# A change to a kernel

A Trainium2 kernel in Tile. Each change is traced through the code before it is run; then its result is given, and at the end why.

## The inputs

From the reference program:

~~~python
D_MODEL = 1024
BATCH = 1
SEQ = 256
DEPTH = 2
DEC_BATCH = 8
DEC_SEQ = 1
PAST_LEN = 256
PAGE_SIZE = 128
HEAD_DIM = 64
D_SB = D_MODEL // 2
D_RWKV = D_MODEL // 2
N_HEADS_SB = D_SB // HEAD_DIM
N_HEADS_RWKV = D_RWKV // HEAD_DIM
RANK_DECAY = D_MODEL // 16
RANK_ICLR = D_MODEL // 16
RANK_GATE = D_MODEL // 8
SB_COLS = 3 * D_SB
RWKV_SPLITS = [D_RWKV, 2 * D_RWKV, 3 * D_RWKV, 3 * D_RWKV + RANK_DECAY, 3 * D_RWKV + RANK_DECAY + RANK_ICLR]
RWKV_COLS = 3 * D_RWKV + RANK_DECAY + RANK_ICLR + RANK_GATE
IN_COLS = SB_COLS + RWKV_COLS
Q_BLOCK = 128
SB_BIAS_LO = -7.0
SB_BIAS_HI = -4.0
S5_GROUP = 16
S5_GROUPS = D_MODEL // S5_GROUP
S5_STATE = 64
D_FF = ((8 * D_MODEL // 3 + 127) // 128) * 128
N_EVEN = (DEPTH + 1) // 2
N_ODD = DEPTH // 2
DN_ALPHA = (2.0 * DEPTH) ** 0.25
DN_BETA = (8.0 * DEPTH) ** -0.25
LN_EPS = 1e-5
GN_EPS = 64e-5
kernel_name = 'hybrid_sb_rwkv7_s5_macaron_deepnorm_step'
_first_inputs = setup_inputs
_narrow_inputs = setup_inputs
~~~

The reference program's inputs, by name, type and shape:

~~~text
x_prompt: float32 [1, 256, 1024]
x_sample: float32 [8, 1, 1024]
cache_k_sb: float32 [1, 20, 128, 8, 64]
cache_v_sb: float32 [1, 20, 128, 8, 64]
page_table: int32 [8, 2]
state_wkv: float32 [1, 8, 8, 64, 64]
state_shift: float32 [1, 8, 1792]
state_s5: float32 [1, 8, 64, 64, 2]
ln_g: float32 [2, 3, 1024]
ln_b: float32 [2, 3, 1024]
ffn1_wg: float32 [2, 1024, 2816]
ffn1_wu: float32 [2, 1024, 2816]
ffn1_wd: float32 [2, 2816, 1024]
ffn2_wg: float32 [2, 1024, 2816]
ffn2_wu: float32 [2, 1024, 2816]
ffn2_wd: float32 [2, 2816, 1024]
w_in_even: float32 [1, 1024, 3328]
w_out_even: float32 [1, 1024, 1024]
sb_bias: float32 [1, 8]
mu_shift: float32 [1, 1792]
w0: float32 [1, 512]
w_w2: float32 [1, 64, 512]
a0: float32 [1, 512]
w_a2: float32 [1, 64, 512]
w_g2: float32 [1, 128, 512]
k_k: float32 [1, 512]
k_a: float32 [1, 512]
r_k: float32 [1, 8, 64]
gn_g: float32 [1, 512]
gn_b: float32 [1, 512]
lam_re: float32 [1, 64, 64]
lam_im: float32 [1, 64, 64]
log_dt: float32 [1, 64]
b_re: float32 [1, 64, 64, 16]
b_im: float32 [1, 64, 64, 16]
c_re: float32 [1, 64, 16, 64]
c_im: float32 [1, 64, 16, 64]
d_skip: float32 [1, 1024]
w_glu_out: float32 [1, 1024, 1024]
w_glu_gate: float32 [1, 1024, 1024]
~~~

## The kernel

This version passes the check below. Parts that the changes do not touch are left out, as marked.

~~~python
import math
from contextlib import ExitStack, contextmanager
import numpy as np
import concourse.bass as bass
import concourse.tile as tile
from concourse import mybir
F32 = mybir.dt.float32
F32R = mybir.dt.float32r
BF16 = mybir.dt.bfloat16
I32 = mybir.dt.int32
AF = mybir.ActivationFunctionType
ALU = mybir.AluOpType
AX = mybir.AxisListType
PSUM = bass.MemoryType.PSUM
DRAM = bass.MemoryType.DRAM
NP = 256
NB = 8
NT = NP + NB
NO = NT + 2
D = 1024
KD = 8
# ... lines 22 to 39 left out
NVEC = 138
# ... lines 41 to 53 left out
NCST = C_CEN + 128
def constants():
    c = np.zeros((128, NCST), np.float32)
    p = np.arange(128)[:, None]
    f = np.arange(128)[None, :]
    c[:, C_ONES:C_ONES + 128] = 1.0 / D
    c[:, C_BONE:C_BONE + 128] = (p // 64 == f // 64)
    t = f % 64
    c[:, C_GRAM:C_GRAM + 128] = np.where(f < 64, t > p % 64, t >= p % 64)
    c[:, C_ID:C_ID + 128] = (p == f)
    c[:, C_TRI:C_TRI + 128] = -1.0 * (p >= f)
    half, b, h = p // 64, (p // 8) % 8, p % 8
    g, m, bb = f // 32, (f % 32) // 8, f % 8
    c[:, C_SEL:C_SEL + 128] = (g % 2 == half) & (b == bb) & (h == 2 * m + g // 2)
    c[:, C_ALL:C_ALL + 128] = -1.0
    for i in range(6):
        w = 2 ** i
        t = np.arange(64)[None, :]
        s = p % 64
        c[:, C_LVL + 64 * i:C_LVL + 64 * i + 64] = ((t // w) % 2 == 1) & (s // w == t // w - 1)
    c[:, C_SCAN:C_SCAN + NT] = 1.0
    c[:, C_SCAN:C_SCAN + NP:64] = 0.0
    c[:, C_SCAN + NP:C_SCAN + NT] = 0.0
    c[:, C_HEAD:C_HEAD + 8] = (p % 32 == np.arange(8)[None, :])
    f = np.arange(64)[None, :]
    c[:, C_DM:C_DM + 64] = (p % 64 == f)
    f = np.arange(128)[None, :]
    c[:, C_CEN:C_CEN + 128] = (p == f) - (p // 64 == f // 64) / 64.0
    return c
# ... lines 83 to 88 stand in the diff
        for k in range(KD):
            for m in range(G1):
                o += [(f + "_wg", layer, k, m), (f + "_wu", layer, k, m)]
    for m in range(G1 if first else 0, KF):
        o += [(f + "_wg", layer, k, m) for k in range(KD)]
# ... lines 94 to 102 left out
GG = 2
def odd_order():
    def glu(k, ms):
        return [(w, 0, k, m) for m in ms for w in ("w_glu_out", "w_glu_gate")]
    o = []
    for k in range(KD - 1):
        o += glu(k, range(GG))
    for k in range(KD - 1):
        o += glu(k, [GG])
    for k in range(KD - 1, KD):
        o += glu(k, range(GG + 1))
    for m in range(GG + 1, KD):
# ... lines 115 to 121 left out
    at, sizes = [0], [2, 4] + [2 * G1] * (KD - 1)
# ... lines 123 to 126 left out
BANKS = dict(A=2, B=3, C=1, D=2)
class Stream:
    def __init__(self, tc, dram, order, raw_p, w_p, ahead):
        self.tc, self.nc, self.dram, self.order = tc, tc.nc, dram, order
        self.raw_p, self.w_p, self.ahead = raw_p, w_p, ahead
        self.at = chunks(len(order))
# ... lines 133 to 137 left out
        self.tiles, self.raws = {}, []
        self.hold = False
        self.after = None
    def load(self, c):
# ... lines 142 to 144 left out
        with ExitStack() as e:
            if self.after:
                e.enter_context(self.tc.issue_after(self.after.ins))
            nc.sync.dma_start(out=raw[:, :w], in_=self.dram[c, :, :w])
        self.raws.append(raw)
    def split(self, c):
# ... lines 151 to 155 left out
        nc.scalar.copy(wh[:, :w], raw[:, :w])
        nc.vector.tensor_tensor(out=wl[:, :w], in0=raw[:, :w], in1=wh[:, :w], op=ALU.subtract)
        self.tiles[c] = (wh, wl)
    def take(self, key):
        assert self.order[self.pos] == key, (self.order[self.pos], key)
# ... lines 161 to 166 left out
        while self.next_split < min(c + 1 + SPLIT * (not self.hold), self.n):
# ... lines 168 to 174 left out
class Trunk:
    def __init__(self, ctx, tc, a, order):
# ... lines 177 to 183 left out
        self.dram = pool("dr", 1, space=DRAM)
        self.psum = pool("ps", 1, space=PSUM)
        self.ws = Stream(tc, a["w"], order, pool("raw", 3), pool("w", 4), 3)
        self.cst = self.const.tile([128, NCST], F32, name="cst")
        self.vec = self.const.tile([128, NVEC], F32, name="vec")
# ... lines 189 to 196 left out
        self.ones = self.cst[:, C_ONES:C_ONES + 128]
        self.ident = self.cst[:, C_ID:C_ID + 128]
    def load(self):
        nc, a = self.nc, self.a
        self.new_x()
        for k0, k1 in ((0, 1), (1, 2), (2, 4), (4, 8)):
            nc.scalar.dma_start(out=self.xn[:, k0:k1, :], in_=a["x"][:, k0:k1, :])
        nc.scalar.dma_start(out=self.vec, in_=a["vec"])
        nc.scalar.dma_start(out=self.cst, in_=a["cst"])
    def split_vec(self):
# ... lines 207 to 209 left out
        nc.vector.tensor_copy(self.gbh, self.vec[:, :96])
        nc.vector.tensor_tensor(out=self.gbl, in0=self.vec[:, :96], in1=self.gbh, op=ALU.subtract)
    def v(self, base, i=0):
        return self.vec[:, base + i:base + i + 1]
    def g(self, ln, k):
        return self.v(V_LN, (ln * KD + k) * 2)
    def b(self, ln, k):
        return self.v(V_LN, (ln * KD + k) * 2 + 1)
    def banks(self, **groups):
        self.groups = {tag: list(g) for tag, g in groups.items()}
    def ps(self, shape, name, tag="mm"):
        g = self.groups[tag].pop(0)
        self.groups[tag].append(g)
        t = self.psum.tile([128, 512], F32, tag=g, name=name, bufs=BANKS[g])
        n = int(np.prod(shape[1:]))
        t = t[:shape[0], :n]
        if len(shape) == 3:
            t = t.rearrange("p (a b) -> p a b", b=shape[2])
        elif len(shape) == 4:
            t = t.rearrange("p (a b c) -> p a b c", b=shape[2], c=shape[3])
        return t
    def block(self, ps, key, xh, xl, start, stop, full=False):
        wh, wl = self.ws.take(key)
        mm = self.nc.tensor.matmul
# ... lines 234 to 236 left out
        mm(ps, lhsT=wh, rhs=xh, start=start, stop=False)
        mm(ps, lhsT=wh, rhs=xl, start=False, stop=False)
# ... lines 239 to 248 left out
    def new_r(self, ln, raw=True, tmp=None, pool=False):
# ... lines 250 to 254 left out
        if raw:
            self.rh = self.xp.tile([128, KD, NO], F32R, tag="rh", name="rh")
            self.rl = self.xp.tile([128, KD, NO], F32R, tag="rl", name="rl")
            s = slice(ln * 16, ln * 16 + 16)
# ... lines 259 to 262 left out
    def put_r(self, ln, m, ps, base=None):
        nc = self.nc
        mm = nc.tensor.matmul
# ... lines 266 to 269 left out
        if m >= H:
            e = self.dk()
            if base is None:
                stt(out=e, in0=self.xn[:, m, :], scalar=ALPHA, in1=self.nmu, op0=ALU.mult, op1=ALU.add)
# ... lines 274 to 276 left out
        elif base is None:
            stt(out=r, in0=self.xn[:, m, :], scalar=ALPHA, in1=ps, op0=ALU.mult, op1=ALU.add)
# ... lines 279 to 282 left out
        if m == H - 1:
# ... lines 284 to 286 left out
            nc.scalar.activation(self.nmu, mu, AF.Copy, scale=-float(KD // H))
            nc.vector.scalar_tensor_tensor(out=self.acc, in0=self.nmu, scalar=float(H), in1=self.acc, op0=ALU.mult, op1=ALU.add)
        for k in () if m < H - 1 else range(H) if m < H else [m]:
# ... lines 290 to 292 left out
            if self.raw:
                last = [nc.scalar.activation(self.rh[:, k, :NT], d, AF.Copy, scale=self.g(ln, k))]
            t = self.sq if k == 0 else self.sp.tile([128, NT], F32, tag="fixt", name="sqk", bufs=3)
            last = [nc.scalar.activation(t, d, AF.Square)]
            if k == KD - 1:
                self.dl, self.var = self.ps([128, NT], "dl", "ms"), self.ps([128, NT], "var", "ms")
                for o, x, y in ((self.dl, self.acc, d), (self.var, self.sq, t)):
# ... lines 300 to 306 left out
            if self.raw:
                self.last_v = stt(out=self.rl[:, k, :NT], in0=d, scalar=self.g(ln, k), in1=self.rh[:, k, :NT],
                                  op0=ALU.mult, op1=ALU.subtract)
        return last
    def table(self, func, after):
        with self.tc.issue_after(after.ins):
            self.nc.scalar.activation(self.eps[:, 2:3], self.eps[:, 0:1], func)
    def stats(self):
# ... lines 315 to 317 left out
        nc.scalar.activation(d2, self.dl, AF.Square)
        self.rstd = self.xp.tile([128, NT], F32, tag="rstd", name="rstd")
        self.last_v = tt(out=self.rstd, in0=self.var, in1=d2, op=ALU.subtract)
        nc.scalar.activation(self.rstd, self.rstd, AF.Sqrt, bias=self.eps[:, 0:1])
        self.nmu = self.xp.tile([128, NT], F32, tag="mu", name="nmu")
        nc.scalar.activation(self.nmu, self.dl, AF.Copy, scale=-1.0)
        self.center(0, 1, nc.vector)
        nc.vector.reciprocal(out=self.rstd, in_=self.rstd)
# ... lines 326 to 332 stand in the diff
        mu = self.sp.tile([128, NT], F32, tag="h", name="mu")
        nc.scalar.copy(mu, self.dl)
        nc.scalar.activation(d2, self.dl, AF.Square)
        v = self.sp.tile([128, NT], F32, tag="fixt", name="v", bufs=3)
        r = lambda k: self.r[:, k, :]
        for k in (7, 6, 5):
            pool(out=r(k), in0=r(k), in1=mu, op=ALU.subtract)
        dve(out=v, in0=self.var, in1=d2, op=ALU.subtract)
        nc.scalar.activation(v, v, AF.Sqrt, bias=self.eps[:, 0:1])
# ... lines 342 to 357 stand in the diff
        e.tensor_tensor(out=d, in0=d, in1=self.nmu[:, None, :].to_broadcast([128, k1 - k0, NT]), op=ALU.add)
    def norm_block(self, ln, k, split=True):
        nc = self.nc
        nc.scalar.activation(self.xn[:, k, :], self.unit(k), AF.Identity, scale=self.g(ln, k), bias=self.b(ln, k))
        if split:
            self.split_block(k)
    def unit(self, k):
        t = self.r[:, k, :]
        self.nc.vector.tensor_tensor(out=t, in0=t, in1=self.rstd, op=ALU.mult)
        return t
    def split_block(self, k):
        nc = self.nc
        nc.scalar.copy(self.xh[:, k, :], self.xn[:, k, :])
        nc.vector.tensor_tensor(out=self.xl[:, k, :], in0=self.xn[:, k, :], in1=self.xh[:, k, :], op=ALU.subtract)
    def new_x(self, split=True):
        self.xn = self.xp.tile([128, KD, NT], F32, tag="xn", name="xn")
# ... lines 374 to 386 left out
    def ffn(self, layer, f, ln_in, ln_out, raw=True):
        nc = self.nc
        with ExitStack() as ctx:
            first = ln_in is None
            self.banks(mm="AABBBC", ms="D", aux="D")
# ... lines 392 to 394 left out
            raw_in = ln_in is not None
            ps = [self.ps([128, NO if raw_in else NT], f"raw{i}") for i in range(2 * G1)]
            xh, xl = (self.rh, self.rl) if raw_in else (self.xh, self.xl)
            for k in range(KD):
                if not raw_in:
                    self.split_block(k)
                for m in range(G1):
                    for i, w in enumerate(("_wg", "_wu")):
                        self.block(ps[2 * m + i], (f + w, layer, k, m), xh[:, k, :], xl[:, k, :], k == 0, k == KD - 1)
            def gate(m, pg, pu):
# ... lines 405 to 407 left out
                nc.vector.scalar_tensor_tensor(out=h, in0=sg, scalar=0.5, in1=pu, op0=ALU.mult, op1=ALU.mult)
                self.last = [nc.scalar.copy(hh[:, m, :], h), self.last_mm]
                self.last_v = nc.vector.tensor_tensor(out=hl[:, m, :], in0=h, in1=hh[:, m, :], op=ALU.subtract)
# ... lines 411 to 417 left out
            else:
                self.new_x()
                done = 0
                for m in range(G1):
# ... lines 422 to 424 left out
                    nc.scalar.activation(sg, tg, AF.Silu, bias=bg)
                    h = self.sp.tile([128, NT], F32, tag="h", name="h")
                    nc.vector.scalar_tensor_tensor(out=h, in0=tu, scalar=bu, in1=sg, op0=ALU.add, op1=ALU.mult)
                    nc.scalar.activation(hh[:, m, :], h, AF.Copy, scale=0.5)
                    nc.vector.scalar_tensor_tensor(out=hl[:, m, :], in0=h, scalar=0.5, in1=hh[:, m, :],
                                                   op0=ALU.mult, op1=ALU.subtract)
                    e = (m + 1) * KD // G1
                    for k in range(done, e):
                        self.norm_block(ln_in, k)
                    done = e
            for m in range(G1, KF):
                pg = self.ps([128, NT], "pg")
                pu = self.ps([128, NT], "pu")
                for ps, w in ((pg, "_wg"), (pu, "_wu")):
                    for k in range(KD):
                        self.block(ps, (f + w, layer, k, m), self.xh[:, k, :], self.xl[:, k, :], k == 0, k == KD - 1)
                last = gate(m, pg, pu)
# ... lines 442 to 444 left out
            self.new_r(ln_out, raw)
            for m in range(KD):
                ps = self.ps([128, NT], "pd")
                for k in range(KF):
                    self.block(ps, (f + "_wd", layer, k, m), hh[:, k, :], hl[:, k, :], k == 0, k == KF - 1)
                self.last = self.put_r(ln_out, m, ps) + [self.last_mm]
                if first:
                    self.advance()
                self.ws.hold = m == KD - 2
# ... lines 454 to 460 stand in the diff
    def even(self, ln_in, ln_out):
        with ExitStack() as ctx:
            self.rw = ctx.enter_context(self.tc.tile_pool(name="rw", bufs=1))
            self._even(ctx, ln_in, ln_out)
    def tw(self, shape, name, bufs=None, tag=None, dt=F32):
# ... lines 466 to 472 left out
    def in_proj(self, mb, ps, raw):
        nc, a = self.nc, self.a
        if raw:
            t, bias = self.fix(ps)
            src, kw = t, dict(bias=bias)
        else:
            src, kw = ps[:, :NT], {}
        if mb < WR:
            which, m = divmod(mb, 4)
            dst = (self.q_t, self.k_t, self.v_t)[which][:, m, :]
            nc.scalar.activation(dst, src, AF.Identity, scale=0.125 if which == 0 else 1.0, **kw)
# ... lines 484 to 487 left out
        nc.scalar.activation(pb[:, 1:], src, AF.Identity, **kw)
        nc.gpsimd.tensor_copy(self.sh_out[:, i, :], pb[:, NP:NP + 1 + NB])
        df = self.tw([128, NT], "df", tag="pb", bufs=4)
        nc.gpsimd.tensor_tensor(out=df[:, :NP], in0=pb[:, 0:NP], in1=pb[:, 1:NP + 1], op=ALU.subtract)
        nc.gpsimd.tensor_tensor(out=df[:, NP:], in0=self.sh_in[:, i, :], in1=pb[:, NP + 1:], op=ALU.subtract)
        if mb == WDA:
            dst = self.wda
        elif mb == WGD:
# ... lines 496 to 499 left out
    def _even(self, ctx, ln_in, ln_out):
        nc, a, cst = self.nc, self.a, self.cst
        mm = nc.tensor.matmul
        raw = ln_in is not None
        bone = cst[:, C_BONE:C_BONE + 128]
        lora = [self.page([128, 512], f"lora{i}") for i in range(2)]
        g2 = self.tw([128, 512], "g2")
        for i in range(2):
            h, o = slice(64 * i, 64 * i + 64), slice(64 - 64 * i, 128 - 64 * i)
# ... lines 509 to 524 left out
        nc.gpsimd.tensor_scalar(out=hv[:, 0:8], in0=self.vec[:, V_W0:V_W0 + 8], scalar1=0.5, scalar2=None, op0=ALU.mult)
        nc.gpsimd.tensor_scalar(out=hv[:, 8:12], in0=self.vec[:, V_KA:V_KA + 4], scalar1=0.5, scalar2=None, op0=ALU.mult)
        nc.gpsimd.tensor_scalar(out=hv[:, 12:16], in0=self.vec[:, V_KA:V_KA + 4], scalar1=-0.5, scalar2=1.0,
# ... lines 528 to 532 left out
        nc.gpsimd.tensor_scalar(out=nmb[:, 0:128], in0=cst[:, C_TRI:C_TRI + 128], scalar1=-NEG, scalar2=None, op0=ALU.mult)
# ... lines 534 to 536 left out
        self.banks(mm="A", rk="B", sa="C", at="D", ms="D")
        ps = [self.ps([128, NO], f"raw{i}", t) for i, t in enumerate(("rk", "rk", "rk", "at", "at", "mm"))]
        for k in range(KD):
            for i, mb in enumerate(FIRST_IN):
                self.block(ps[i], ("w_in_even", 0, k, mb), self.rh[:, k, :], self.rl[:, k, :], k == 0, k == KD - 1)
        self.new_x()
        for i, mb in enumerate(FIRST_IN):
            self.in_proj(mb, ps[i], True)
            if i == 1:
                for k in range(KD):
                    self.norm_block(ln_in, k)
# ... lines 548 to 551 left out
        for mb in NEXT_IN:
            next(prep, None)
            for _ in self.proj(mb):
                pass
        for _ in prep:
# ... lines 557 to 570 left out
        for i, _ in enumerate(self.rwkv_inverse()):
# ... lines 572 to 581 left out
        for _ in tokens:
            pass
        gate = self.rwkv_gate()
        for i, _ in enumerate(self.rwkv_chain(bone)):
# ... lines 586 to 593 left out
        for _ in states:
# ... lines 595 to 598 left out
        for c in range(3):
            self.split_out(self.YT, 4, slice(c * 64, c * 64 + 64))
        self.split_out(self.YT, 4, slice(192, NT))
        for _ in samples:
            next(side, None)
        for _ in side:
            pass
        self.new_r(ln_out, tmp=lambda: self.tmp([128, NT], "dk"), pool=True)
        for m in range(KD):
            self.ws.hold = m == KD - 1
# ... lines 609 to 611 left out
            self.put_r(ln_out, m, ps, self.xn[:, m, :])
        self.stats()
    def other_half(self, bone, sbb, idb, nmb):
# ... lines 615 to 627 left out
        for s in (slice(0, 128), slice(128, NP)):
# ... lines 629 to 632 left out
        self.split_out(self.q_t, 0, slice(NP, NT))
        while self.stage < 4:
            yield
        for m in range(KD):
# ... lines 637 to 641 left out
            nc.vector.scalar_tensor_tensor(out=self.xn[:, m, :], in0=self.xn[:, m, :], scalar=ALPHA, in1=ps,
# ... lines 643 to 650 left out
        ps = self.ps([128, NT], "pi")
# ... lines 652 to 661 left out
    def rwkv_first(self, lora, hv):
        nc = self.nc
        mm = nc.tensor.matmul
# ... lines 665 to 667 left out
        nc.scalar.activation(self.gd, self.gd, AF.Tanh, scale=0.5)
        nc.vector.tensor_scalar(out=self.gd, in0=self.gd, scalar1=0.5, scalar2=0.5, op0=ALU.mult, op1=ALU.add)
        self.lw, self.ti = self.slot([128, 4, NT], "lw"), self.slot([128, 4, NT], "ti")
        for m in range(4):
            pz = self.ps([128, NT], "pz", "rk")
            mm(pz, lhsT=lora[0][:, m * 128:m * 128 + 128], rhs=wa, start=True, stop=True)
            nc.scalar.activation(self.lw[:, m, :], pz, AF.Tanh, scale=0.5, bias=hv[:, m:m + 1])
            pa = self.ps([128, NT], "pa", "rk")
            mm(pa, lhsT=lora[1][:, m * 128:m * 128 + 128], rhs=wa, start=True, stop=True)
            last = nc.scalar.activation(self.ti[:, m, :], pa, AF.Tanh, scale=0.5, bias=hv[:, 4 + m:5 + m])
        with self.tc.issue_after(last.ins):
            self.tables = self.load_exp_ln()
    def rsqrt(self, o, x):
        nc = self.nc
        with self.tc.issue_after(self.tables.ins):
            nc.scalar.activation(o, x, AF.Ln)
            nc.scalar.activation(o, o, AF.Exp, scale=-0.5)
# ... lines 685 to 687 left out
    def rwkv_prep(self, hv, bone):
        nc, cst = self.nc, self.cst
        mm = nc.tensor.matmul
        E1 = self.slot([128, 4, 4, 65], "E1")
        En = self.slot([128, 4, NP], "En")
# ... lines 693 to 696 left out
        self.K = K = self.slot([128, 4, NP], "K")
        self.B = B = self.slot([128, 4, NP], "B")
        self.eC = self.tw([128, 4, 4], "eC")
        scan_mask = cst[:, C_SCAN:C_SCAN + NT]
        c4 = lambda t: t.rearrange("p (c t) -> p c t", t=64)
        yield
        for m in range(4):
            kr, lw, ti = self.kr_t[:, m, :], self.lw[:, m, :], self.ti[:, m, :]
            sq = self.tmp([128, NT], "t0")
            nc.scalar.activation(sq, kr, AF.Square, scale=self.v(V_KK, m))
# ... lines 707 to 716 left out
            with self.tc.issue_after(self.tables.ins):
                nc.scalar.activation(E1[:, m, :, 1:65], c4(cs[:, :NP]), AF.Exp, scale=-CW)
                nc.scalar.copy(self.eC[:, m, :, None], E1[:, m, :, 64:65])
                nc.scalar.activation(sv[:, m, 1, :], cs[:, NP:], AF.Exp, scale=-CW)
                nc.scalar.activation(En[:, m, :], cs[:, :NP], AF.Exp, scale=CW)
# ... lines 722 to 728 left out
            nc.vector.tensor_tensor(out=ar[:, m, :, 0, :], in0=c4(kk[:, :NP]), in1=E1[:, m, :, 0:64], op=ALU.mult)
            nc.vector.tensor_tensor(out=B[:, m, :], in0=kki[:, :NP], in1=En[:, m, :], op=ALU.mult)
            nc.gpsimd.tensor_tensor(out=K[:, m, :], in0=kf[:, :NP], in1=En[:, m, :], op=ALU.mult)
            for i, x in ((2, kf), (4, kk), (5, kki)):
                nc.gpsimd.tensor_copy(sv[:, m, i, :], x[:, NP:])
            yield
        for m in range(4):
            r = self.r_t[:, m, :]
            nc.vector.tensor_tensor(out=ar[:, m, :, 1, :], in0=c4(r[:, :NP]), in1=E1[:, m, :, 1:65], op=ALU.mult)
            nc.gpsimd.tensor_copy(sv[:, m, 0, :], r[:, NP:])
    def rwkv_tokens(self, bone):
# ... lines 740 to 749 left out
        for m in range(4):
            vr = self.vr_t[:, m, :]
            nc.gpsimd.tensor_copy(self.sv[:, m, 3, :], vr[:, NP:])
# ... lines 753 to 790 left out
    def rwkv_inverse(self):
        nc, cst = self.nc, self.cst
        mm = nc.tensor.matmul
# ... lines 794 to 801 left out
        S = [slice(0, 8), slice(8, 16)]
# ... lines 803 to 834 left out
    def rwkv_chain(self, bone):
        nc = self.nc
        mm = nc.tensor.matmul
# ... lines 838 to 840 left out
        S = None
        for c in range(4):
# ... lines 843 to 854 left out
            pu = self.ps([128, 4, 64], "pU", "rk")
# ... lines 856 to 900 left out
        mm = nc.tensor.matmul
# ... lines 902 to 906 left out
        mm(yc, lhsT=self.cst[:, C_CEN:C_CEN + 128], rhs=self.YT[:, :, s], start=True, stop=True)
# ... lines 908 to 918 left out
        nc.scalar.activation(x, pv, AF.Identity, scale=-0.5 / 64, bias=self.eps[:, 3:4])
# ... lines 920 to 930 left out
    def attention(self, sbb, idb, nmb):
        nc, cst = self.nc, self.cst
        mm = nc.tensor.matmul
# ... lines 934 to 986 left out
        nc.scalar.activation(o, o, AF.Exp, scale=-1.0)
        nc.scalar.activation(o, o, AF.Ln, bias=1.0)
        nc.vector.scalar_tensor_tensor(out=o, in0=z, scalar=0.0, in1=o, op0=ALU.max, op1=ALU.add)
    def sample_scores(self, sbb, idx):
        nc, cst, a = self.nc, self.cst, self.a
        mm = nc.tensor.matmul
# ... lines 993 to 1023 left out
    def sample_values(self, idx):
        nc, cst, a = self.nc, self.cst, self.a
        mm = nc.tensor.matmul
        z, sp = self.z_s, self.sp_s
        pc = self.ps([128, NB, 2, 8], "pc", "sa")
        mm(pc, lhsT=cst[:, C_TRI:C_TRI + 128], rhs=sp, start=True, stop=False)
        mm(pc[:, :, 0, :], lhsT=cst[:, C_ALL:C_ALL + 128], rhs=sp[:, :, 1, :], start=False, stop=True)
# ... lines 1031 to 1035 left out
        hd = cst[:, C_HEAD:C_HEAD + 8]
# ... lines 1037 to 1062 left out
        mm(pt, lhsT=oc.rearrange("p g d -> p (g d)"), rhs=self.ident, is_transpose=True, start=True, stop=True)
        for g in range(2):
            for h2 in range(2):
                i = pt[g * 64:g * 64 + 64, :].rearrange("p (b r) -> p r b", b=4)[:, h2:8:2, :]
                nc.vector.tensor_copy(self.q_t[h2 * 64:h2 * 64 + 64, :, NP + 4 * g:NP + 4 * g + 4], i)
    def sample_rwkv(self):
        nc, cst, a = self.nc, self.cst, self.a
        mm = nc.tensor.matmul
# ... lines 1071 to 1075 left out
        nc.scalar.copy(st, pv)
        sd = self.dram.tile([6, NB, 512], F32, tag="sd", name="sd")
# ... lines 1078 to 1093 left out
        S = load(0)
        for h in range(4):
            s = slice(8 * h, 8 * h + 8)
            f = slice(512 * h, 512 * h + 512)
# ... lines 1098 to 1108 left out
            nc.vector.tensor_tensor(out=S, in0=S, in1=t, op=ALU.subtract)
# ... lines 1110 to 1115 left out
        py = self.ps([128, 32], "psy", "rk")
        for g in range(4):
            mm(py[32 * g:32 * g + 32, :], lhsT=ys, rhs=cst[:, C_SEL + 32 * g:C_SEL + 32 * g + 32], start=True, stop=True)
        nc.scalar.copy(self.YT[:, :, NP:NT], py.rearrange("p (m b) -> p m b", b=NB))
    def complex(self, scr):
        nc = self.nc
        Q = 32
        tt = nc.vector.tensor_tensor
        M, A_, S_ = ALU.mult, ALU.add, ALU.subtract
# ... lines 1125 to 1145 left out
    def s5_first(self, scr):
        nc, a, cst = self.nc, self.a, self.cst
        mm = nc.tensor.matmul
        Q, SL, SR = 32, 4, 8
# ... lines 1150 to 1153 left out
        M, A_, S_ = ALU.mult, ALU.add, ALU.subtract
# ... lines 1155 to 1158 left out
        def rint(o, x, scale):
            vs(out=o, in0=x, scalar1=scale, scalar2=None, op0=M)
            vs(out=o, in0=o, scalar1=12582912.0, scalar2=None, op0=A_)
            vs(out=o, in0=o, scalar1=12582912.0, scalar2=None, op0=S_)
        def less(x, n, parts):
            for c in parts:
# ... lines 1165 to 1252 left out
        self.gxd = self.dram.tile([128, Q, 2, 64], F32, name="gxd")
        self.kd = kd = self.dram.tile([Q, 2, 16, 64], F32, name="kd")
# ... lines 1255 to 1258 left out
        for s in range(Q // SL + LAG):
            if s < Q // SL:
                q = slice(s * SL, s * SL + SL)
# ... lines 1262 to 1266 left out
                nc.scalar.copy(gx[:, :, 0, :, 0], cG[:, :, 0])
# ... lines 1268 to 1272 left out
            if s == 10:
                self.wd = wd = self.dram.tile([4, 2, Q, 2, 64], F32, name="wd")
                wt = t_([128, 2, 2, 64], "wt")
                with self.behind():
                    for i in range(2):
# ... lines 1278 to 1280 left out
                        nc.scalar.copy(wt[:, i], ps)
                        for j in range(2):
                            nc.gpsimd.dma_start(out=wd[2 * i + j].rearrange("g q r p -> (q r) g p"), in_=wt[64 * j:64 * j + 64, i])
            if s >= LAG:
                with self.behind():
# ... lines 1286 to 1288 left out
                    nc.scalar.copy(gc, gx[:, :, :, :, 1:5])
# ... lines 1290 to 1301 left out
                    nc.scalar.copy(kt[:, e % 4 * SL // 2:(e % 4 + 1) * SL // 2], pk)
# ... lines 1303 to 1312 left out
        self.as0d = self.dram.tile([128, 2, Q, NB], F32, name="as0d")
        nc.gpsimd.dma_start(out=self.as0d, in_=as0)
        yield
    def s5_second(self, pool, scr):
        nc, a, cst = self.nc, self.a, self.cst
        Q, SL, SR = 32, 4, 8
        self.FT = FT = pool.tile([128, Q, 2, 64], F32, name="FT")
        self.T = T = pool.tile([128, Q, 64], F32, name="T")
# ... lines 1321 to 1326 stand in the diff
        wd, kd = self.wd, self.kd
        co, si, rho4 = self.turn
        us = scr.tile([128, 6, 2, Q], F32, name="us")
        seen = scr.tile([128, 1], F32, name="seen")
        @contextmanager
# ... lines 1332 to 1342 left out
        self.rotd = self.dram.tile([128, Q // 4, 3, 4, 64], F32, name="rotd")
        uv = [(us[:, i, 0], us[:, i, 1]) for i in range(6)]
        nc.vector.tensor_copy(us[:, 0, 0], co)
        nc.vector.tensor_copy(us[:, 0, 1], si)
# ... lines 1347 to 1350 left out
        for s in range(Q // SR):
            q = slice(s * SR, s * SR + SR)
# ... lines 1353 to 1360 left out
            nc.scalar.copy(rot[:, :, 2, :, 1:64], q4(rho4).to_broadcast([128, SR // 4, 4, 63]))
# ... lines 1362 to 1381 left out
        for s in range(Q // SL):
            q = slice(s * SL, s * SL + SL)
# ... lines 1384 to 1397 left out
            tt(out=F1, in0=x, in1=u, op=A_)
            yield
        dU = scr.tile([128, Q], F32, name="dU")
        with now():
            nc.gpsimd.dma_start(out=dU, in_=a["dU"])
# ... lines 1403 to 1408 stand in the diff
            q = slice(s * SL, s * SL + SL)
            u = t_([128, SL, 64], "fu")
            tt(out=u, in0=dm[:, None, :].to_broadcast([128, SL, 64]), in1=dU[:, q, None].to_broadcast([128, SL, 64]), op=M)
            ci = lambda t: t.rearrange("p q (c i) -> p q c i", i=4)
            tt(out=ci(u), in0=ci(u), in1=T[:, q].rearrange("p q (i c) -> p q c i", i=4), op=A_)
            nc.scalar.copy(T[:, q], u)
            if s % 2:
                yield
    def odd(self, ln_in, ln_out):
        nc, a = self.nc, self.a
        mm = nc.tensor.matmul
        Q = 32
        H = [slice(0, 64), slice(64, 128)]
        with ExitStack() as ctx:
            self.banks(mm="BBBC", fb="A", yb="D", ms="D")
# ... lines 1424 to 1426 left out
                rot = p.tile([128, 3, 4, 64], F32, tag="rot", name="rot", bufs=3)
                e.dma_start(out=rot, in_=self.rotd[:, k])
                gx = p.tile([128, 4, 2, 64], F32, tag="gx", name="gx", bufs=3)
                e.dma_start(out=gx, in_=self.gxd[:, 4 * k:4 * k + 4])
                tabs[k] = rot, gx
# ... lines 1432 to 1438 stand in the diff
            fs = p.tile([128, 2, Q, NB], F32, name="fs")
# ... lines 1440 to 1470 stand in the diff
            def tt(o, x, y, op, e=nc.vector):
                e.tensor_tensor(out=o, in0=x, in1=y, op=op)
            def tl(name, w=64):
                return p.tile([128, 4, w], F32, tag="tl", name=name, bufs=6)
            def tl2(name):
                return p.tile([128, 2, 4, 64], F32, tag="tl2", name=name, bufs=4)
            def states(k):
                nonlocal pair
                q = slice(4 * k, 4 * k + 4)
                rot, gx = tabs[k]
                f = [self.ps([128, 4, 72], "f", "fb") for r in range(2)]
                for r in range(2):
                    if r:
                        fill()
                    for i in range(4):
                        for h in H:
                            pair = mm(f[r][h, i, :], lhsT=self.FT[h, 4 * k + i, r, :], rhs=U[h, 4 * k + i, 8:80], start=True, stop=True)
# ... lines 1488 to 1495 left out
                for r in range(2):
                    nc.scalar.copy(fs[:, r, q], f[r][:, :, 64:72])
                N = parts[k % 2]
                nc.scalar.copy(N[:, 0:2, :, 0:8], self.s0[:, :, q])
# ... lines 1500 to 1506 left out
                nc.scalar.copy(pcol[:, :, q], N[:, :, :, 72])
                less = p.tile([128, 4, 64], F32, tag="less", name="less", bufs=2)
                nc.scalar.activation(less, gx[:, :, 0, :], AF.Copy, scale=-1.0)
                tabs[k] = N, gx, less
            zs = {}
            def readout(k):
                nonlocal pair, gelu
                N, gx, less = tabs[k]
                py = self.ps([128, 4, 72], "py", "yb")
                for i in range(4):
                    for h in H:
                        mm(py[h, i, :], lhsT=self.T[h, 4 * k + i, :], rhs=U[h, 4 * k + i, 0:72], start=i == 0, stop=False)
# ... lines 1519 to 1530 left out
            def gates(k):
                nonlocal pair
                z = self.ps([128, 4, 72], "z", "yb")
                for j in range(4):
                    for i in range(4):
                        pair = mm(z[32 * i:32 * i + 32, j, :], lhsT=self.sel[:, j, :], rhs=zs[k][:, i, :], start=True, stop=True)
                zh, zl = self.xh[:, k, :], self.xl[:, k, :]
                j4 = lambda t: t[:, :NP].rearrange("p (j c) -> p j c", j=4)
                nc.scalar.copy(j4(zh), z[:, :, 8:72])
                nc.scalar.copy(zh[:, NP:], z[:, 0, 0:8])
                nc.vector.tensor_tensor(out=j4(zl), in0=z[:, :, 8:72], in1=j4(zh), op=ALU.subtract)
                nc.vector.tensor_tensor(out=zl[:, NP:], in0=z[:, 0, 0:8], in1=zh[:, NP:], op=ALU.subtract)
            def gate_blocks(ks, ms):
                for k in ks:
                    for m in ms:
                        for i, w in enumerate(("w_glu_out", "w_glu_gate")):
                            with self.tc.issue_after(pair.ins):
                                self.block(glu[2 * m + i], (w, 0, k, m), self.xh[:, k, :], self.xl[:, k, :], k == 0, k == KD - 1, k == 0 and m < GG)
                            yield
            def run(blocks):
                for _ in blocks:
                    pass
            def fill(n=1):
                nonlocal free
                n = min(n, free) if begun else 0
                for _ in range(n):
                    next(blocks)
                free -= n
            blocks = gate_blocks(range(KD - 1), range(GG))
            free, begun = 0, False
            for k in range(KD + 1):
                if k < KD:
                    states(k)
                if k > 1:
                    gates(k - 2)
                    free += 2 * GG
# ... lines 1567 to 1573 stand in the diff
            glu += [self.ps([128, NT], f"glu{i}", "fb") for i in range(2)]
            run(gate_blocks(range(KD - 1), [GG]))
            gates(KD - 1)
            run(gate_blocks([KD - 1], range(GG + 1)))
            tt(s_out, s_out, fs, ALU.add, nc.gpsimd)
            nc.gpsimd.tensor_copy(p_out[:, :, 1], pcol[:, 1])
            tt(p_out[:, :, 0], pcol[:, 0], pcol[:, 3], ALU.subtract, nc.gpsimd)
            nc.sync.dma_start(out=a["s_s5"], in_=s_out)
            nc.sync.dma_start(out=a["p_s5"], in_=p_out)
            self.new_r(ln_out, tmp=lambda: tl("dk", 72).rearrange("p q c -> p (q c)")[:, :NT])
            for m in range(KD):
                if m <= GG:
                    po, pg = glu[2 * m], glu[2 * m + 1]
# ... lines 1587 to 1592 left out
                tanh = nc.scalar.activation(t, pg, AF.Tanh, scale=0.5)
# ... lines 1594 to 1597 left out
                nc.vector.tensor_tensor(out=h[:, :NP].rearrange("p (c j) -> p j c", j=4),
                                        in0=t[:, :NP].rearrange("p (j c) -> p j c", j=4),
                                        in1=po[:, :NP].rearrange("p (j c) -> p j c", j=4), op=ALU.mult)
                nc.vector.tensor_tensor(out=h[:, NP:], in0=t[:, NP:], in1=po[:, NP:], op=ALU.mult)
                self.put_r(ln_out, m, h)
            self.stats()
def trunk(tc, a, order):
    nc = tc.nc
    with ExitStack() as ctx:
        t = Trunk(ctx, tc, a, order)
        t.load()
        with tc.tile_pool(name="s5f", bufs=1) as scr:
# ... lines 1610 to 1612 left out
        with tc.tile_pool(name="s5p", bufs=1) as keep:
            with tc.tile_pool(name="s5s", bufs=1) as scr:
# ... lines 1615 to 1617 left out
                for _ in t.side:
# ... lines 1619 to 1625 left out
def _columns(x):
    return x.T.reshape(x.shape[1] // 128, 128, -1).transpose(1, 0, 2)
def _rows(x):
    return x.transpose(2, 1, 0).reshape(x.shape[2], -1)
def _weights(inp, order):
    at = chunks(len(order))
    o = np.zeros((len(at) - 1, BPC, 128, 128), np.float32)
    c = 0
    v = {}
    for i, (name, layer, k, m) in enumerate(order):
        if name not in v:
            w = inp[name]
            v[name] = w.reshape(w.shape[0], w.shape[1] // 128, 128, w.shape[2] // 128, 128)
        c += i == at[c + 1]
        o[c, i - at[c]] = v[name][layer, k, :, m, :]
    return o.transpose(0, 2, 1, 3).reshape(len(at) - 1, 128, BPC * 128)
def _vectors(inp):
    ln = np.stack([inp["ln_g"].reshape(6, 8, 128), inp["ln_b"].reshape(6, 8, 128)], -1)
    cols = [ln.transpose(2, 0, 1, 3).reshape(128, 96), inp["mu_shift"][0].reshape(14, 128).T]
    for name in ("w0", "a0", "k_k", "k_a", "r_k", "gn_g", "gn_b"):
        cols.append(inp[name][0].reshape(4, 128).T)
    return np.concatenate(cols, 1)
def _s5(inp):
    def pairs(v):
        return np.moveaxis(v.reshape((32, 2, 64) + v.shape[2:]), 0, 2).reshape((128, 32) + v.shape[2:])
    dt = np.broadcast_to(inp["log_dt"][0][:, None], (64, 64))
    b = np.stack([inp["b_re"][0], inp["b_im"][0]], 1).reshape(32, 2, 2, 64, 16)
    c = np.stack([inp["c_re"][0], inp["c_im"][0]], 1).reshape(32, 2, 2, 16, 64)
    d = inp["d_skip"][0].reshape(32, 32).T
    return {
        "lam": np.stack([pairs(inp["lam_re"][0]), pairs(inp["lam_im"][0]), pairs(dt)], 1),
        "bF": np.repeat(b.transpose(1, 4, 0, 2, 3).reshape(32, 32, 2, 64), 4, axis=0),
        "cbG": np.stack([c.transpose(1, 4, 0, 2, 3).reshape(128, 32, 2, 16),
                         b.transpose(1, 3, 0, 2, 4).reshape(128, 32, 2, 16)], 2),
        "dU": np.repeat(d, 4, axis=0),
        "s5_in": inp["state_s5"][0].reshape(8, 32, 2, 64, 2).transpose(2, 3, 4, 1, 0).reshape(128, 2, 32, 8),
    }
def host_inputs(inp, order):
# ... lines 1664 to 1670 stand in the diff
        "cache_k": inp["cache_k_sb"].reshape(-1, 512), "cache_v": inp["cache_v_sb"].reshape(-1, 512),
        "s_wkv_in": state.reshape(128, 2048),
    }
    ins.update(_s5(inp))
    return {k: np.ascontiguousarray(v) for k, v in ins.items()}
def host_outputs(o):
# ... lines 1677 to 1683 left out
    return (y[None, :NP], y[NP:, None], k[None, None, :NP], v[None, None, :NP], pw, sh[None, :1], p5,
            k[None, NP:, None], v[None, NP:, None], sw, sh[None, 1:], s5)
def kernel(**inputs):
    import concourse.bacc as bacc
    from concourse.bass_utils import run_bass_kernel_spmd
    order = weight_order()
    ins = host_inputs({k: np.asarray(v) for k, v in inputs.items()}, order)
# ... lines 1691 to 1695 left out
    with tile.TileContext(nc) as tc:
        trunk(tc, a, order)
    r = run_bass_kernel_spmd(nc, [{"in_" + k: v for k, v in ins.items()}], core_ids=[0])
    o = {k: r.results[0]["out_" + k] for k in _OUTS}
    return tuple(np.ascontiguousarray(v) for v in host_outputs(o))
~~~

## The check

Each version is built for the chip and then run in the instruction-level simulator with its race detector on. The run must end, and the outputs must be finite and agree with the reference within bounds. A version can fail by a data race, a semaphore race, a deadlock, NaN or inf, wrong values, a read of memory that it has not written, or a refusal by the build. The simulator fills memory that was never written with NaN and refuses most reads of bytes that still belong to an earlier tile. Tile gives a tile its slot at its first write; tiles of one tag take their slots in the order in which the code first writes them, while other ready work may be reordered; a deadlock over slots is found when the kernel is built. The race detector takes semaphore waits and drains, with what follows from them, as order. Queue order serves between TensorE's matmuls and transposes, except in the row-tile case below; on another engine it does not order a compute instruction's write after an earlier compute instruction's read, whatever the distance. It also counts as data races, when nothing orders them, two engines on one PSUM bank and 32-partition quadrant, reads included; two matmuls from different row tiles of one tiling mode into one bank and quadrant; and two Pool instructions in which different Q7 cores both read or both write the same 16 partitions, the cores being counted from each operand's start partition. A wait on an engine's compute instruction covers its earlier compute instructions. Most reads of SBUF or PSUM bytes last written under another tensor's name are refused, padding included.

## Change 1, to the kernel above

~~~diff
--- before.py
+++ after.py
@@ -83,6 +83,9 @@
 def select():
     p, i, g = np.arange(128)[:, None, None], np.arange(4)[None, :, None], np.arange(32)[None, None, :]
     return (p == 4 * g + i).astype(np.float32)
+def spread():
+    p, j, m = np.arange(128)[:, None, None], np.arange(4)[None, :, None], np.arange(128)[None, None, :]
+    return (m == 4 * (p % 32) + j).astype(np.float32)
 def gu(layer, f, first):
     o = []
     if first:
@@ -326,7 +329,7 @@
         self.ws.hold = False
         for k0, k1 in ((1, 2), (2, 4), (4, 6), (6, 8)):
             self.center(k0, k1, nc.gpsimd)
-    def finish(self, ln, out):
+    def quick_stats(self):
         nc = self.nc
         dve, pool = nc.vector.tensor_tensor, nc.gpsimd.tensor_tensor
         d2 = self.sp.tile([128, NT], F32, tag="fixt", name="d2", bufs=3)
@@ -342,16 +345,24 @@
         for k in range(2):
             dve(out=r(k), in0=r(k), in1=self.dl, op=ALU.subtract)
         nc.vector.reciprocal(out=self.var, in_=v)
+        self.ws.hold = False
+    def quick_unit(self, k):
+        r, dve = self.r[:, k, :], self.nc.vector.tensor_tensor
+        if 2 <= k < 5:
+            dve(out=r, in0=r, in1=self.dl, op=ALU.subtract)
+        dve(out=r, in0=r, in1=self.var, op=ALU.mult)
+        return r
+    def finish(self, ln, out):
+        nc = self.nc
+        self.quick_stats()
         self.new_x(split=False)
         for k in range(KD):
-            if 2 <= k < 5:
-                dve(out=r(k), in0=r(k), in1=self.dl, op=ALU.subtract)
-            dve(out=r(k), in0=r(k), in1=self.var, op=ALU.mult)
+            r = self.quick_unit(k)
             if k in (4, 7):
-                nc.vector.tensor_scalar(out=self.xn[:, k, :], in0=r(k), scalar1=self.g(ln, k), scalar2=self.b(ln, k),
+                nc.vector.tensor_scalar(out=self.xn[:, k, :], in0=r, scalar1=self.g(ln, k), scalar2=self.b(ln, k),
                                         op0=ALU.mult, op1=ALU.add)
             else:
-                nc.scalar.activation(self.xn[:, k, :], r(k), AF.Identity, scale=self.g(ln, k), bias=self.b(ln, k))
+                nc.scalar.activation(self.xn[:, k, :], r, AF.Identity, scale=self.g(ln, k), bias=self.b(ln, k))
             nc.sync.dma_start(out=out[:, k, :], in_=self.xn[:, k, :])
     def center(self, k0, k1, e):
         d = self.r[:, k0:k1, :]
@@ -454,7 +465,9 @@
                 if first and m == KD - 2:
                     for _ in self.side:
                         pass
-            if ln_out < 5:
+            if ln_out == 3:
+                self.quick_stats()
+            elif ln_out < 5:
                 self.stats()
             else:
                 self.finish(ln_out, self.a["y"])
@@ -1321,6 +1334,7 @@
         self.s0 = pool.tile([128, 2, Q, NB], F32, name="s0")
         self.as0 = pool.tile([128, 2, Q, NB], F32, name="as0")
         self.sel = pool.tile([128, 4, 32], F32, name="sel")
+        self.selu = pool.tile([128, 4, 128], F32, name="selu")
         t_, cmul, cmul_b = self.complex(scr)
         tt = nc.vector.tensor_tensor
         M, A_, S_ = ALU.mult, ALU.add, ALU.subtract
@@ -1403,6 +1417,7 @@
             nc.gpsimd.dma_start(out=self.s0, in_=a["s5_in"])
             nc.gpsimd.dma_start(out=self.as0, in_=self.as0d)
             nc.gpsimd.dma_start(out=self.sel, in_=a["sel"])
+            nc.gpsimd.dma_start(out=self.selu, in_=a["selu"])
         dm = cst[:, C_DM:C_DM + 64]
         yield
         for s in range(Q // SL):
@@ -1432,7 +1447,6 @@
             for k in range(3):
                 tables(k, nc.sync)
             U = p.tile([128, Q, 80], F32, name="U")
-            us = p.tile([128, KD, 4, 80], F32, name="us")
             s_out = self.as0
             p_out = p.tile([128, Q, 2], F32, name="p_out")
             pcol = p.tile([128, 4, Q], F32, name="pcol")
@@ -1440,31 +1454,18 @@
             parts = [p.tile([128, 4, 4, 73], F32, name=f"N{i}") for i in range(2)]
             for t in parts:
                 nc.gpsimd.memset(t[:, :, :, 0:9], 0.0)
-            usd = self.dram.tile([D, 4, 80], F32, name="usd")
             self.new_x(split=False)
-            nc.gpsimd.memset(us[:, :, :, 0:8], 0.0)
-            nc.gpsimd.memset(us[:, :, :, 72:80], 0.0)
             for k in range(KD):
-                t = self.unit(k)
-                kw = dict(scale=self.g(ln_in, k), bias=self.b(ln_in, k))
-                nc.scalar.activation(us[:, k, :, 8:72], t[:, :NP].rearrange("p (c j) -> p j c", j=4), AF.Identity, **kw)
-                nc.scalar.activation(us[:, k, 0, 0:8], t[:, NP:], AF.Identity, **kw)
-                if k == 0:
-                    nc.scalar.activation(us[:, k, 3, 72:80], t[:, NP:], AF.Identity, **kw)
-                else:
-                    nc.gpsimd.tensor_copy(us[:, k, 3, 72:80], us[:, k, 0, 0:8])
-                if k == 0:
+                nc.scalar.activation(self.xn[:, k, :], self.quick_unit(k), AF.Identity, scale=self.g(ln_in, k), bias=self.b(ln_in, k))
+                pu = self.ps([128, 4, 80], "pu")
+                x = self.xn[:, k, :]
+                xj = x[:, :NP].rearrange("p (c j) -> p j c", j=4)
+                for n, (o, j, v) in enumerate([(slice(8, 72), j, xj[:, j, :]) for j in range(4)]
+                                              + [(slice(0, 8), 0, x[:, NP:]), (slice(72, 80), 3, x[:, NP:])]):
                     for i in range(4):
-                        nc.sync.dma_start(out=U[:, i, :], in_=us[32 * i:32 * i + 32, 0])
-                elif k % 2:
-                    k0 = max(k - 1, 1)
-                    d = usd[k0 * 128:(k + 1) * 128]
-                    nc.sync.dma_start(out=d.rearrange("(k p) j t -> p k (j t)", p=128), in_=us[:, k0:k + 1].rearrange("p k j t -> p k (j t)"))
-                    read = nc.sync.dma_start(out=U[:, 4 * k0:4 * k + 4, :], in_=d.rearrange("(q g) j t -> (g j) q t", g=32))
-                    if k == 1:
-                        self.ws.after = read
-            for k in range(KD):
-                nc.scalar.activation(self.xn[:, k, :], self.r[:, k, :], AF.Identity, scale=self.g(ln_in, k), bias=self.b(ln_in, k))
+                        R = slice(32 * i, 32 * i + 32)
+                        mm(pu[:, i, o], lhsT=self.selu[R, j, :], rhs=v[R], start=n == 0 and i == 0, stop=n >= 3)
+                nc.vector.tensor_copy(U[:, 4 * k:4 * k + 4, :], pu)
             self.new_h()
             glu = [self.ps([128, NT], f"glu{i}") for i in range(2 * GG)]
             pair = gelu = None
@@ -1567,7 +1568,6 @@
                 if k == 3:
                     begun = True
                     fill(4 * GG)
-                    self.ws.after = None
                 if k:
                     readout(k - 1)
             run(blocks)
@@ -1664,7 +1664,7 @@
     x = np.concatenate([inp["x_prompt"][0], inp["x_sample"][:, 0]])
     state = inp["state_wkv"][0].reshape(8, 8, 2, 32, 64).transpose(2, 0, 1, 3, 4)
     ins = {
-        "w": _weights(inp, order), "x": _columns(x), "cst": constants(), "sel": select(), "vec": _vectors(inp),
+        "w": _weights(inp, order), "x": _columns(x), "cst": constants(), "sel": select(), "selu": spread(), "vec": _vectors(inp),
         "lora": np.concatenate([inp["w_w2"][0], inp["w_a2"][0]]), "g2": inp["w_g2"][0],
         "shift": _columns(inp["state_shift"][0]), "sb_bias": np.broadcast_to(inp["sb_bias"][0], (128, 8)),
         "pages": inp["page_table"].reshape(1, 16),
~~~

### Trace

1. Hunks in order.
- `spread()`: new constant [128, 4, 128], 1 where `m == 4 * (p % 32) + j`.
- `finish` is split into `quick_stats` (adds `self.ws.hold = False`), `quick_unit(k)` and a thinner `finish`; touches `self.r`, PSUM tiles `self.dl`, `self.var` (group "ms", tag D).
- `ffn`: `ln_out == 3` calls `quick_stats` in place of `stats`.
- `s5_second`: new SBUF tile `selu` [128, 4, 128] fp32 and its GpSimd DMA from `a["selu"]`.
- `odd`: `us`, `usd`, two memsets, the DMAs and `self.ws.after` go. Each k writes `xn[:, k, :]`, takes a PSUM tile `pu` [128, 4, 80] from group "mm", issues 24 matmuls and copies `pu` into `U[:, 4k:4k+4, :]`.
- `self.ws.after = None` goes; `host_inputs` gains "selu".

2. `finish`. For each k the sequence is subtract `dl` for k = 2, 3, 4, multiply by `var`, then the affine: the same instructions as before, in the same order. `hold = False` at the last layer only lets the stream split ahead, bounded by `self.n`. Behaviour is unchanged.

3. Is `r` centred exactly once on the ln 3 path? `quick_stats` subtracts `mu` from k = 7, 6, 5 on GpSimd and `dl` from k = 0, 1 on VectorE; `quick_unit` covers k = 2, 3, 4. All eight blocks get one subtraction. GpSimd reads `mu`, the SBUF copy made by `nc.scalar.copy(mu, self.dl)`, so it has no PSUM operand. Each VectorE op has at most one PSUM input, `dl` or `var`. `var` holds the reciprocal, written in fp32 by `nc.vector.reciprocal(out=self.var, in_=v)` before its first read. The call site that passes `ln_in` to `odd` is left out; four layer norms (0 to 3) precede the odd mixer, which fits `ln_out == 3`.

4. Do `dl` and `var` hold PSUM slots that `odd` needs? They occupy both D slots (`D=2`), `dl` until `quick_unit(4)` and `var` until `quick_unit(7)`. In `odd`, `yb="D"` is first written in `readout(0)`. The last readers of `dl` (k = 4) and `var` (k = 7) depend only on `r`, never on `py`, so the slots are released without a cycle.

5. Slots of `pu`. `mm="BBBC"` rotates: k = 0, 1, 2 take B, k = 3 takes C, k = 4, 5, 6 take B, k = 7 takes C. Eight calls restore the list to B, B, B, C, so the four `glu` tiles get the same tags as before. Each `pu` is released by its `tensor_copy`, which waits on its own matmuls. Size: 4 × 80 = 320 fp32 = 1280 bytes, inside one [128, 512] tile, which is one 2 KiB bank.

6. Values. `out = lhsT.T @ rhs`: `pu[m, i, o] = sum over g of selu[32i+g, j, m] * v[32i+g]`, non-zero only for m = 4g + j. The old path gave `U[(g j), q, t]` = feature 32q + g, phase j, with q = 4k + i. The partition m = 4g + j and q = 4k + i match. Columns 0:8 carry the sample tokens at j = 0 and zeros on other partitions; columns 72:80 carry them at j = 3. That reproduces the removed memsets and copies. Columns 0:8, 8:72 and 72:80 cover all 80, so the copy reads no unwritten PSUM.

7. Accumulation flags. `start=n == 0 and i == 0` is true once. The Trainium skill, page "PSUM — Partial Sum Buffer", states that the first-matmul flag clears the written bits of the whole bank on the quadrants written, and that later groups on disjoint columns then overwrite. The output spans 128 partitions, so all four quadrants clear. For n = 0: i = 0 writes columns 8:72, i = 1 overwrites 88:152, i = 2 168:232, i = 3 248:312. For n = 1, 2, 3 the bits are set and the sums add. For n = 4, 5 the columns are fresh and are overwritten. In issue order the numbers are right.

8. Operand legality. `lhsT=self.selu[R, j, :]` is [32, 128] and `rhs=v[R]` is [32, 64] or [32, 8], both fp32 in SBUF, both starting at partition 32i, i.e. 0, 32, 64, 96. The Trainium skill, page "TensorE: Matmul & The Clock Gate", allows tile positions at those four starts, the row taken from where the operands start; it also says K = 32 matmuls in distinct row groups run concurrently and that a row-tiled packing sends its outputs to as many banks as there are row tiles. The strided `xj[:, j, :]` is an element step of 4 within the partition. No refusal follows from the printed lines.

9. Do the matmuls' neighbours on TensorE collide? Trip k = 0, n = 0:
- i = 0: row tile 0, partitions 0..127 of `pu`, columns 8:72.
- i = 1: row tile 32, same partitions, columns 88:152.
- i = 2, 3: row tiles 64 and 96, columns 168:232 and 248:312.
All four are in the same tiling mode (K = 32, M = 128) and write the same bank on all four quadrants. They write disjoint columns of one tile, so there is no data dependence between them, and Tile gives two TensorE instructions on one bank queue order only. The check does not accept queue order across row tiles. The only waits come from `xn[:, 0, :]`, `selu` and the slot of `pu`, all met ahead of the first matmul; nothing makes i = 1 wait for the completion of i = 0. The Trainium skill, page "PSUM — Partial Sum Buffer", states that different row tiles cannot use one bank at once and that software has to separate them. The passing `mm(f[r][h, i, :], lhsT=self.FT[h, ...])` differs: each row half writes its own partition half, so the quadrants are disjoint. Here they coincide. The pattern repeats for every n and every k up to k = 7, n = 5. This is a PSUM bank conflict on every schedule.

10. `selu`. It is written by `nc.gpsimd.dma_start(out=self.selu, in_=a["selu"])` into the kept pool before `odd` reads it, fp32 to fp32. It adds 2048 bytes per partition while `us` (8 × 4 × 80 × 4 = 10240 bytes) leaves `odd`. The `s5s` phase grows by 2048 bytes; its total cannot be formed from the printed lines. The lines that declare the inputs in `a` are left out.

11. Removed block. The waits that go are those on `us` and `usd`, which no printed line uses any more, and the issue-order edge `self.ws.after`, which stays `None` from the constructor. `U` is now written by VectorE and read by TensorE, a tracked tile dependence; the copy from `pu` is tracked against its matmuls. `xn` gets the same affine of the normalised `r` as the removed second loop.

12. Weighing. Slots, values, flags and first writes close in steps 2 to 8, 10 and 11. A refusal for space in the `s5s` phase, or a builder check on the matmuls, is possible but not shown by any printed line. The fault in step 9 is certain once the run reaches `odd`: at k = 0, n = 0, the matmuls for i = 0 and i = 1 write one bank and quadrant from different row tiles without a semaphore. The forecast is a data race.

Verdict before the run: it fails with a data race (chance of passing: 4 in 100).

### Result

The version failed with a data race.

~~~text
PsumBankConflict: PSUM bank conflict (core 0): PE WRITE(pu_11373) and the earlier PE WRITE(pu_11373) both use PSUM bank 4, partitions 0-31, and nothing orders them: the earlier instruction is PE instruction #6674 and engine PE is only synchronized with PE instructions through #6673. PSUM collision: two Tensor Engine matmuls from different row tiles (stationary operands at SBUF partitions 0 and 32, tiling mode 32x128) write the same PSUM bank quadrant (partitions 0-127 and 0-127) without ordering. The PE array runs different row tiles of one tiling mode concurrently; on trn2 this is NRT error 1004 (PSUM_COLLISION) at 4 or more fp32 columns per matmul and silently wrong sums at 1-2 columns.
Prior Instruction I-11374 :  PE Matmult wait:S[Activation_49]>=746 out=[dt.float32@pu_11373_set+8:[[512, 128], [1, 64]]] in=[dt.float32@xn_11370_set:[[2112, 32], [4, 64]], dt.float32@selu_6634_set:[[512, 32], [1, 128]]] start_tensor_calc=True stop_tensor_calc=False tile_size=(32, 128) tile_position=(0, 0) 
Current Instruction I-11375 :  PE Matmult out=[dt.float32@pu_11373_set+88:[[512, 128], [1, 64]]] in=[dt.float32@xn_11370_set+67584:[[2112, 32], [4, 64]], dt.float32@selu_6634_set+16384:[[512, 32], [1, 128]]] start_tensor_calc=False stop_tensor_calc=False tile_size=(32, 128) tile_position=(32, 0) 
~~~

## Trying a fix

Step 9 found this: I-11374 is i = 0 at n = 0 (pu_11373+8, row tile 0), I-11375 is i = 1 (+88, row tile 32). Both write bank 4, partitions 0-127, with no wait. Each row tile needs its own bank, which the four "mm" slots can supply.

~~~diff
--- before.py
+++ after.py
@@ -1458,5 +1458,5 @@
             for k in range(KD):
                 nc.scalar.activation(self.xn[:, k, :], self.quick_unit(k), AF.Identity, scale=self.g(ln_in, k), bias=self.b(ln_in, k))
-                pu = self.ps([128, 4, 80], "pu")
+                pu = [self.ps([128, 80], f"pu{i}") for i in range(4)]
                 x = self.xn[:, k, :]
                 xj = x[:, :NP].rearrange("p (c j) -> p j c", j=4)
@@ -1465,6 +1465,7 @@
                     for i in range(4):
                         R = slice(32 * i, 32 * i + 32)
-                        mm(pu[:, i, o], lhsT=self.selu[R, j, :], rhs=v[R], start=n == 0 and i == 0, stop=n >= 3)
-                nc.vector.tensor_copy(U[:, 4 * k:4 * k + 4, :], pu)
+                        mm(pu[i][:, o], lhsT=self.selu[R, j, :], rhs=v[R], start=n == 0, stop=n >= 3)
+                for i in range(4):
+                    nc.vector.tensor_copy(U[:, 4 * k + i, :], pu[i])
             self.new_h()
             glu = [self.ps([128, NT], f"glu{i}") for i in range(2 * GG)]
~~~

Each trip takes B, B, B, C: four banks, one row tile in each. Reuse in the next trip waits for the VectorE copy, which waits for its matmuls. Thirty-two calls restore the rotation before `glu`. `start` at n = 0 now clears each bank once; columns 0:8 and 72:80 are still overwritten. SBUF use is unchanged. A wrong value or race in the shortened statistics path, hidden so far, is the remaining risk. A pass is likely. Chance of passing: 85 in 100.

The patched version stopped with an error in the simulator.

~~~text
RuntimeError: I-11393: start=False matmul into pu0_11373 outside an open accumulation group in that PSUM bank (none started, already stopped, or the data belongs to another group): missing start=True?
~~~

### A second try, on top of the first

The bank conflict of the first try is gone; its patch fell short by keeping a fault that the conflict hid. I-11393 is a matmul with `start=False` into pu0_11373 outside an open group. The four names pu0 to pu3 likely take 11373 to 11376, so I-11377 is n = 0, i = 0, and sixteen matmuls later I-11393 is n = 4, i = 0, the sample columns 0:8. The change's `stop=n >= 3` closes the bank's group at n = 3, while n = 4 and n = 5 still write there without a start. A new start would be unneeded: the one at n = 0 cleared the whole bank, so fresh columns overwrite. The repair is to keep each bank's group open until its last matmul, n = 5. The printed `readout` likewise starts once, then goes on to fresh columns with `stop=False`.

~~~diff
--- before.py
+++ after.py
@@ -1465,5 +1465,5 @@
                     for i in range(4):
                         R = slice(32 * i, 32 * i + 32)
-                        mm(pu[i][:, o], lhsT=self.selu[R, j, :], rhs=v[R], start=n == 0, stop=n >= 3)
+                        mm(pu[i][:, o], lhsT=self.selu[R, j, :], rhs=v[R], start=n == 0, stop=n == 5)
                 for i in range(4):
                     nc.vector.tensor_copy(U[:, 4 * k + i, :], pu[i])
~~~

Each of the four banks now has one group: start at n = 0, stop at n = 5, then the copy. Columns 8:72 are never named by the stopping matmul, but the message speaks of a group per bank, and `sample_values` also stops on part of `pc`. The operands and slots stay as they were. The risk left is a fault later in `odd`, such as a wrong value or an unordered access that no run has reached yet. A pass is likely. Chance of passing: 84 in 100.

The patched version passed the check.

The passing run confirms four banks and one group per bank. It cures the conflict; the new `stop` changes only what the simulator counts as an open group. Given up: each trip takes all four "mm" slots, so a block's matmuls into a bank wait for the previous block's copy out of that bank. "The printed `readout` likewise starts once": `start=i == 0` stands inside `for h in H`, so it starts once per partition half. The patched version was not run on a chip.

## Why change 1 failed

The deciding rule is on the Trainium skill's page "PSUM — Partial Sum Buffer": different row tiles may not use one bank at once, even on disjoint columns, and software must separate them. The old DMA path issued no such matmuls. The second rule is the simulator's: as its message puts it, a matmul without start needs an open group in its bank. A chip would be harmed by the first: at 64 fp32 columns the skill page and the message both give error 1004 (not run on a chip). The second would not harm it: by the same page the last-matmul flag has no observable effect there.

The trace in hindsight. Step 9 decided it, and it holds. Step 7 weighed `start` and the written bits but not `stop=n >= 3`, so step 12's claim that the flags close missed the second fault, which the first try's run then showed.

Step 3 inferred from a count of layer norms that `odd` follows `ln_out == 3`, the call site being left out; step 10 rested on left-out input declarations and an unformed space total. The run reaching I-11375 settles the build doubts of steps 8, 10 and 12: the build accepted the operands, `a["selu"]` and the extra 2048 bytes. The failing run compared no outputs. The patched version's did, and they agree with the reference, which bears out the selection arithmetic of step 6 and the shortened statistics path of step 3, but not the single-tile flags of step 7.

To carry over. When a change adds matmuls with K below 128 whose operands start at different partition offsets, check that matmuls from different row tiles do not write the same PSUM bank and quadrant without a wait between them; disjoint columns of one tile do not separate them, a PSUM tile per row tile does. For the simulator, check too that no matmul without a start follows a `stop` in its bank and quadrant before a new start.
